# A change to a kernel

A Trainium2 kernel in Tile. Each change is traced through the code before it is run; then its result is given, and at the end why.

## The inputs

From the reference program:

~~~python
D_MODEL = 1024
BATCH = 1
SEQ = 512
DEPTH = 2
DEC_BATCH = 8
DEC_SEQ = 8
PAST_LEN = 2048
PAGE_SIZE = 128
N_META = 16
MIX_WIDTH = D_MODEL
SB_HEADS = 8
SB_WIDTH = MIX_WIDTH // 2
SB_HEAD_DIM = SB_WIDTH // SB_HEADS
SB_BIAS_INIT = -6.0
Q_BLOCK = 128
POOL_WINDOWS = (2, 4, 8, 16)
POOL_GROUPS = len(POOL_WINDOWS)
POOL_WIDTH = MIX_WIDTH // 2
POOL_GROUP_DIM = POOL_WIDTH // POOL_GROUPS
POOL_CTX = max(POOL_WINDOWS) - 1
LRU_WIDTH = D_MODEL
LRU_BLOCKS = 8
LRU_BLOCK_DIM = LRU_WIDTH // LRU_BLOCKS
LRU_CONV = 4
LRU_C = 8.0
FFN_DIM = 2816
FFN_CONV = 3
LN_EPS = 1e-5
DN_ALPHA = (2.0 * DEPTH) ** 0.25
DN_BETA = (8.0 * DEPTH) ** -0.25
N_SB_LAYERS = (DEPTH + 1) // 2
N_LRU_LAYERS = DEPTH // 2
kernel_name = 'hybrid_stickbreak_pool_rglru_convffn_step'
~~~

The reference program's inputs, by name, type and shape:

~~~text
x_prompt: float32 [1, 512, 1024]
x_sample: float32 [8, 8, 1024]
cache_sb_k: float32 [1, 160, 128, 8, 64]
cache_sb_v: float32 [1, 160, 128, 8, 64]
page_table: int32 [8, 16]
state_pool: float32 [1, 8, 15, 512]
state_lru_conv: float32 [1, 8, 3, 1024]
state_lru_h: float32 [1, 8, 1024]
state_ffn_conv: float32 [2, 8, 2, 2816]
meta_tokens: float32 [16, 1024]
sb_w_in: float32 [1, 1024, 2048]
sb_logit_bias: float32 [1, 8]
sb_w_out: float32 [1, 1024, 1024]
pool_w: float32 [1, 4, 128, 128]
pool_scale: float32 [1, 512]
lru_w_in: float32 [1, 1024, 2048]
lru_conv_w: float32 [1, 4, 1024]
lru_conv_b: float32 [1, 1024]
lru_w_a: float32 [1, 8, 128, 128]
lru_b_a: float32 [1, 1024]
lru_w_x: float32 [1, 8, 128, 128]
lru_b_x: float32 [1, 1024]
lru_lambda: float32 [1, 1024]
lru_w_out: float32 [1, 1024, 1024]
ffn_w_up: float32 [2, 1024, 5632]
ffn_conv_w: float32 [2, 3, 2816]
ffn_conv_b: float32 [2, 2816]
ffn_w_down: float32 [2, 2816, 1024]
ln_g: float32 [2, 2, 1024]
ln_b: float32 [2, 2, 1024]
~~~

## The kernel

This version passes the check below. Parts that the changes do not touch are left out, as marked.

~~~python
from contextlib import ExitStack, nullcontext
from collections import deque
from functools import partial
from itertools import chain
import concourse.bass as bass
import concourse.tile as tile
from concourse import mybir
from concourse._compat import with_exitstack
F32 = mybir.dt.float32
F32R = mybir.dt.float32r
BF16 = mybir.dt.bfloat16
I32 = mybir.dt.int32
AF = mybir.ActivationFunctionType
OP = mybir.AluOpType
PSUM = bass.MemoryType.PSUM
D = 1024
KB = 8
NMETA, SEQ = 16, 512
TP = NMETA + SEQ
NS, TS = 8, 8
T = TP + NS * TS
HEADS, HD = 8, 64
PAGE, NPAGES = 128, 16
FFN = 2816
FB = FFN // 128
LGROUPS = ((0, 3), (3, 8))
GROUPS = ((0, 8), (8, 16), (16, 22))
CW = 296
CH = ((0, CW), (CW, T))
SKIP = 14
CH2 = ((SKIP, CW), (CW, T))
ALPHA = 4.0 ** 0.25
EPS = 1e-5
NEG = -1e30
ORDER = ('w0 r0 r1 r2 r3 p0 g0 p1 B01 g1 r4 p2 r5 p3 E01 B23 g2 g3 w1 p4 r6 p5 E23 B45 r7 g4 p6 g5 p7 E45 B67 g6 g7 E67 '
         'o0 o1 o2 o3 o4 o5 o6 o7')
NR = 2
HPS, HPN, HP = 400, 200, 10
KEPT = 3
LAG = 2
STEP = 3.5
HQ, EP = 19, 14
PRO = 6
JOINT = 4
WINDOWS = (2, 4, 8, 16)
CTX = 15
BW = 3 + TP + NS * 11
XW = TP + NS * (1 + TS)
CX = ((0, XW // 2), (XW // 2, XW))
_SM = {}
# ... lines 51 to 55 left out
NSM = _n
_CN = {}
# ... lines 58 to 61 left out
NCN = _n
@with_exitstack
def trunk(ctx: ExitStack, tc: tile.TileContext, I, O):
    nc = tc.nc
    pe, act, dve, pool, sp = nc.tensor, nc.scalar, nc.vector, nc.gpsimd, nc.sync
    con = ctx.enter_context(tc.tile_pool(name="con", bufs=1))
    wp = ctx.enter_context(tc.tile_pool(name="wp", bufs=3))
    xo = ctx.enter_context(tc.tile_pool(name="xo", bufs=8))
    hq = ctx.enter_context(tc.tile_pool(name="hq", bufs=HQ))
    lp = ctx.enter_context(tc.tile_pool(name="lp", bufs=1))
    sm = con.tile([128, NSM], F32, name="sm")
    ident = con.tile([128, 128], F32, name="ident")
    pti = con.tile([1, NS * NPAGES], I32, name="pti")
    nhb = con.tile([128, 10], F32, name="nhb")
    def smc(k, i):
        a = _SM[k][0] + i
        return sm[:, a:a + 1]
    def smr(k):
        return sm[:, _SM[k][0]:_SM[k][1]]
    zero = con.tile([128, 1], F32, name="zero")
    dve.memset(zero, 0.0)
    junk = con.tile([128, 1], F32, name="junk")
    ones = con.tile([128, 128], F32, name="ones")
    dve.memset(ones, 1.0 / D)
    def split(h, l, src, le=None):
        act.activation(h, src, AF.Copy)
        (le or dve).tensor_tensor(l, src, h.bitcast(F32), op=OP.subtract)
    wcfg = {"n": 0, "pools": [(wp, "whl")], "dma": sp}
    def weights(src, nk, le=None, parts=1, between=None):
        raw = wp.tile([128, 1024], F32, tag="wraw", name="wraw", bufs=2)
        wpool, tag = wcfg["pools"][wcfg["n"] % len(wcfg["pools"])]
        wcfg["n"] += 1
        w = wpool.tile([128, 2, 1024], F32R, tag=tag, name="whl")
        step = nk * 128 // parts
        for i in range(parts):
            if len(src.shape) == 3:
                wcfg["dma"].dma_start(raw[:, :nk * 128].rearrange("p (b n) -> p b n", b=src.shape[1]), src)
            else:
                wcfg["dma"].dma_start(raw[:, i * step:i * step + step], src[:, i * step:i * step + step])
        for i in range(parts):
            c = slice(i * step, i * step + step)
            split(w[:, 0, c], w[:, 1, c], raw[:, c], le)
            if between is not None:
                between(i)
        return w
    def mm3(ps, w, xh, xl, lo, hi, nk, k0=0, k1=None):
        n = 3 * k0
        k1 = nk if k1 is None else k1
        for wi, x in ((0, xh), (1, xh), (0, xl)):
            for k in range(k0, k1):
                s = slice(k * 128, (k + 1) * 128)
                pe.matmul(ps, lhsT=w[:, wi, s], rhs=x[k][:, lo:hi],
                          start=(n == 0), stop=(n == 3 * nk - 1))
                n += 1
    def blk(name, dt=F32):
        return hq.tile([128, T], dt, tag="q", name=name)
    def pairA(pfx, i, n=T):
        return (xo.tile([128, XW], F32R, tag="xh", name=f"{pfx}h{i}")[:, :n],
                xo.tile([128, XW], F32R, tag="xl", name=f"{pfx}l{i}")[:, :n])
    def tilesA(pfx):
        t = [pairA(pfx, i) for i in range(KB)]
        return [a for a, _ in t], [b for _, b in t]
    def tilesB(pfx):
        return ([blk(f"{pfx}h{i}", F32R) for i in range(KB)], [blk(f"{pfx}l{i}", F32R) for i in range(KB)])
    rr = {0: [lp.tile([128, CW], F32, name=f"r0_{m}") for m in range(KB)]}
    psum, lpool = {}, {0: lp}
    class Residual:
        def __init__(self, wsrc, nk, ih, il, gain, ln, last=False, chunks=CH, keep=3):
            self.__dict__.update(wsrc=wsrc, nk=nk, ih=ih, il=il, gain=gain, ln=ln, last=last, chunks=chunks, keep=keep)
            self.w = {}
            self.pend = deque()
            self.c, self.rest, self.first, self.s, self.dev = {}, {}, {}, {}, {}
            self.xh = self.xl = None
        def x(self, ci, m):
            lo, hi = self.chunks[ci]
            return rr[ci][m][:, lo - CH[ci][0]:hi - CH[ci][0]]
        def lt(self, ci, tag):
            lo, hi = self.chunks[ci]
            tag += str(ci)
            return lpool[ci].tile([128, CH[ci][1] - CH[ci][0]], F32, tag=tag, name=tag, bufs=2 if tag[:2] == "sq" else 1)[:, :hi - lo]
        def ps(self, ci, name):
            lo, hi = self.chunks[ci]
            return psum["l"](name)[:, :hi - lo]
        def mms(self, ci):
# ... lines 146 to 148 left out
            for n, m in enumerate(range(KB) if ci == 0 else range(KB - 1, -1, -1)):
                w = self.w.pop(m, None)
                if w is None:
                    w = weights(self.wsrc[m], nk)
                if ci == 0 and m >= KB - self.keep:
                    self.w[m] = w
                p = psum["d"]("pr")[:, :hi - lo]
                mm3(p, w, self.ih, self.il, lo, hi, nk, 0, nk // 2)
                yield 0.19 * nk, 0.09 * nk
                mm3(p, w, self.ih, self.il, lo, hi, nk, nk // 2, nk)
                if prev is not None:
                    prev()
                prev = partial(self.post, ci, m, p, n)
                yield 0.19 * nk, 0.09 * nk
            self.finish(ci, prev)
        def both(self, nj):
# ... lines 165 to 167 left out
            seq += [(m, 1) for m in range(KB - 1, nj - 1, -1)]
            late = deque()
            for m, ci in seq:
                lo, hi = self.chunks[ci]
                if m not in ws:
                    ws[m] = weights(self.wsrc[m], nk)
                p = psum["d"]("pr")[:, :hi - lo]
                for k in (0, nk // 2):
                    mm3(p, ws[m], self.ih, self.il, lo, hi, nk, k, nk // 2 if k == 0 else nk)
                    if seen[0] == KB:
                        self.pop(late.popleft())
                if prev is not None:
                    prev()
                prev = partial(self.post, ci, m, p, seen[ci])
                seen[ci] += 1
                if ci:
                    del ws[m]
                if (m, ci) == (KB - 1, 0):
                    late.extend([1, 1, 2, 2] + [1] * (2 * (KB - nj) - 4))
# ... lines 187 to 189 left out
        def finish(self, ci, prev):
            self.pend.append(prev)
            self.pend.append(partial(self.stats, ci))
            for m in range(KB):
                self.pend.append(partial(self.urgent, HPN, self.norm, ci, m))
        def urgent(self, n, f, *args):
            with tc.high_priority(n):
                f(*args)
        def post(self, ci, m, p, n):
            x = self.x(ci, m)
            dve.scalar_tensor_tensor(x, x, self.gain, p, op0=OP.mult, op1=OP.add)
            if n == 0:
                self.c[ci] = [self.lt(ci, t) for t in ("S1", "S2")]
                self.rest[ci] = []
                q = self.ps(ci, "sh")
                pe.matmul(q, lhsT=ones, rhs=x, start=True, stop=True)
                self.s[ci] = q
                if "hold" not in psum:
                    self.s[ci] = self.lt(ci, "s")
                    act.activation(self.s[ci], q, AF.Copy)
            S1, S2 = self.c[ci]
            dve.scalar_tensor_tensor(x, self.s[ci], -float(KB), x, op0=OP.mult, op1=OP.add)
# ... lines 212 to 216 left out
            act.activation(sq, x, AF.Square)
            if self.last and ci == 1 and n >= KB - NR:
                self.rest[ci].append((x, sq))
            else:
                dve.tensor_tensor(S1, self.first.pop(ci, S1), x, op=OP.add)
                pool.tensor_tensor(S2, S2, sq, op=OP.add)
        def stats(self, ci):
            S1, S2 = self.c[ci]
            del self.s[ci]
            mu, q2 = self.ps(ci, "mu"), self.ps(ci, "q2")
            rest = self.rest[ci]
            for p, S, k in ((mu, S1, 0), (q2, S2, 1)):
                for i, r in enumerate([S] + [x[k] for x in rest]):
                    pe.matmul(p, lhsT=ones, rhs=r, start=i == 0, stop=i == len(rest))
            self.c[ci] = mu, q2
            self.urgent(HPS, self.deviation, ci, S1, S2)
        def deviation(self, ci, S1, S2):
            mu, q2 = self.c[ci]
            act.activation(S1, mu, AF.Square)
            act.activation(junk, mu[:, :1], AF.Abs_reciprocal_sqrt, scale=0.0, bias=ones[:, :1])
            self.dev[ci] = dve.scalar_tensor_tensor(S2, q2, EPS, S1, op0=OP.add, op1=OP.subtract)
            act.activation(S1, S2, AF.Abs_reciprocal_sqrt)
            t = self.lt(ci, "sq")
            dve.scalar_tensor_tensor(t, S1, -0.5, S1, op0=OP.mult, op1=OP.mult)
            dve.tensor_tensor(t, t, S2, op=OP.mult)
            dve.scalar_tensor_tensor(q2, t, 1.5, S1, op0=OP.add, op1=OP.mult)
            if not self.last and self.xh is None:
                self.xh, self.xl = tilesB("x")
        def norm(self, ci, m):
            lo, hi = self.chunks[ci]
            mu, rs = self.c[ci]
            x = self.x(ci, m)
            g, b = smc("lng", self.ln * 8 + m), smc("lnb", self.ln * 8 + m)
            with tc.issue_after(self.dev[ci].ins):
                dve.tensor_tensor(x, x, mu, op=OP.subtract)
            dve.scalar_tensor_tensor(x, x, g, rs, op0=OP.mult, op1=OP.mult)
            act.activation(x, x, AF.Identity, bias=b)
            if self.last:
                sp.dma_start(O["y"][:, m, lo - SKIP:hi - SKIP], x)
            else:
                h = self.xh[m][:, lo:hi]
                act.activation(h, x, AF.Copy)
                pool.tensor_tensor(self.xl[m][:, lo:hi], x, h.bitcast(F32), op=OP.subtract)
        def pop(self, n=1):
            for _ in range(n):
                if self.pend:
                    self.pend.popleft()()
        def second(self):
            for k, _ in enumerate(self.mms(1)):
                if k == 0:
                    self.pop()
                elif k >= 2:
                    self.pop(1 if k < 12 else 2)
    with ExitStack() as c1:
        kvp = c1.enter_context(tc.tile_pool(name="kvp", bufs=3))
        p1 = c1.enter_context(tc.tile_pool(name="p1", bufs=1))
        tp = c1.enter_context(tc.tile_pool(name="tp", bufs=7))
        ps = c1.enter_context(tc.tile_pool(name="ps1", bufs=1, space=PSUM))
        def pst(tag, name):
            return ps.tile([128, 512], F32, tag=tag, name=name, bufs={"d": 2, "z": 2, "t": 2}.get(tag, 1))
        psum["d"] = partial(pst, "d")
        psum["l"] = partial(pst, "z")
        def tmp(name, dt=F32, n=T):
            return hq.tile([128, n], dt, tag="q", name=name)
        def small(name):
            return tp.tile([128, 257], F32, tag="s", name=name)
        xh, xl = tilesA("x")
        def load_x():
            lo, hi = CH[0]
            for i in range(KB):
                sp.dma_start(rr[0][i], I["xT"][:, i, lo:hi])
                split(xh[i][:, lo:hi], xl[i][:, lo:hi], rr[0][i])
        raw = wp.tile([128, 1024], F32, tag="wraw", name="wraw", bufs=2)
        w0 = wp.tile([128, 2, 1024], F32R, tag="whl", name="whl")
        xr = []
        for i in range(KB):
            if i % 2 == 0:
                sp.dma_start(raw[:, i * 128:i * 128 + 256], I["w_qk"][0][:, i * 128:i * 128 + 256])
            xr.append(tmp(f"xr{i}", n=T - CW))
            sp.dma_start(xr[i], I["xT"][:, i, CH[1][0]:])
        for i in range(KB):
            if i % 2 == 0:
                c = slice(i * 128, i * 128 + 256)
                split(w0[:, 0, c], w0[:, 1, c], raw[:, c])
            split(xh[i][:, CH[1][0]:], xl[i][:, CH[1][0]:], xr[i])
        wqk = [w0, weights(I["w_qk"][1], KB)]
        load_x()
# ... lines 304 to 309 left out
        cn = p1.tile([128, 66], F32, name="cn")
        sp.dma_start(cn, I["const"][:, _CN["inv"][0]:])
        mk = tmp("mk")
        sp.dma_start(mk[:, :464], I["const"][:, 128:592])
        mb = p1.tile([128, 128 + 464], BF16, name="mb")
# ... lines 315 to 320 left out
        def qk(m, ch, w):
            lo, hi = CH[ch]
            p = pst("d", "pqk")[:, :hi - lo]
            for k in (0, 4):
                mm3(p, w, xh, xl, lo, hi, KB, k, k + 4)
                if k == 0:
                    yield 1.5, 0.73
            if m < 4:
                act.activation(qT[m][:, lo:hi], p, AF.Copy)
            else:
                act.activation(kT[m - 4][:, lo:hi], p, AF.Copy)
                if ch == 0:
                    sp.dma_start(O["kT"][:, m - 4, :], kT[m - 4])
            yield 1.5, 0.73
        order = [(0, 1)]
        for m in range(1, KB):
# ... lines 337 to 345 left out
        for b in range(2):
            t = p1.tile([128, 4, 4, 32], F32, name=f"qb{b}")
# ... lines 348 to 354 left out
        qt = p1.tile([128, 4, 32], F32, name="qt")
# ... lines 356 to 360 left out
        qz = [[p1.tile([128, 128], F32, name=f"qz{h2}_{i}") for i in range(2)] for h2 in range(2)]
        for h2 in range(2):
            for t in qz[h2]:
                pool.memset(t[64 - h2 * 64:128 - h2 * 64, :], 0.0)
        ots = p1.tile([128, 4, 80], F32, name="ots")
        st = {}
        def weigh(z, n, bias, nbias, carry, new):
            sg = new("sg")
            kp = new("kp")
            act.activation(sg[:, :n], z[:, :n], AF.Sigmoid, bias=bias, scale=0.125)
            act.activation(kp[:, :n], z[:, :n], AF.Sigmoid, bias=nbias, scale=-0.125)
            dve.tensor_tensor_scan(kp[:, n - 1::-1], kp[:, n - 1::-1], zero.to_broadcast([128, n]),
                                   1.0 if carry is None else carry, op0=OP.mult, op1=OP.add)
            if carry is None:
                dve.tensor_tensor(sg[:, :n - 1], sg[:, :n - 1], kp[:, 1:n], op=OP.mult)
            else:
                pool.tensor_copy(kp[:, n:n + 1], carry)
                dve.tensor_tensor(sg[:, :n], sg[:, :n], kp[:, 1:n + 1], op=OP.mult)
            return sg, kp[:, 0:1]
        def g_v():
            v.extend(hq.tile([128, 512], F32, tag="q", name=f"v{i}") for i in range(5))
            for half in range(2):
                w = [weights(I["w_v"][2 * half + i], KB) for i in range(2)]
                for i in range(5):
                    n = 128 if i < 4 else T - SEQ
                    p = pst("d", "pv")[:n, :256]
                    j = 0
                    for k in range(KB):
                        s = slice((k % 4) * 256, (k % 4 + 1) * 256)
                        for x, wi in ((xh, 0), (xl, 0), (xh, 1)):
                            pe.matmul(p, lhsT=x[k][:, i * 128:i * 128 + n], rhs=w[k // 4][:, wi, s],
                                      start=(j == 0), stop=(j == 3 * KB - 1))
                            j += 1
                    act.activation(v[i][:n, half * 256:(half + 1) * 256], p, AF.Copy)
                    if half == 1:
                        sp.dma_start(O["v"][i * 128:i * 128 + n, :], v[i][:n, :])
                    yield 2.6, 0.6
            st["v"] = True
        def g_qk():
            for m in range(KB - KEPT, KB):
                yield from qk(m, 0, wqk[m])
        def g_pool():
            pout = p1.tile([128, 4, 1 + NS, CTX], F32, name="pout")
            sp.dma_start(pout[:, :, 1:, :], I["st_pool"])
            dd = {}
            for g in (3, 2, 1, 0):
                w = weights(I["w_u"][g], KB)
                if g == 0:
                    wpl = weights(I["w_pool"], 4)
                W = WINDOWS[g]
                ue = [tmp(f"ue{g}"), small(f"us{g}")]
                nP = CTX + TP
                nS = NS * (CTX + TS)
                pool.memset(ue[0][:, :CTX], 0.0)
                us = ue[1][:, :nS].rearrange("p (s n) -> p s n", s=NS)
                pool.tensor_copy(us[:, :, :CTX], pout[:, g, 1:, :])
                for lo, hi in CH:
                    p = pst("d", "pu")[:, :hi - lo]
                    mm3(p, w, xh, xl, lo, hi, KB, 0, 4)
                    yield 1.5, 0.73
                    mm3(p, w, xh, xl, lo, hi, KB, 4, 8)
                    e = min(hi, TP)
                    act.activation(ue[0][:, CTX + lo:CTX + e], p[:, :e - lo], AF.Copy)
                    if hi > TP:
                        act.activation(us[:, :, CTX:], p[:, TP - lo:].rearrange("p (s n) -> p s n", s=NS), AF.Copy)
                    yield 1.5, 0.73
                pool.tensor_copy(pout[:, g, 0, :], ue[0][:, nP - CTX:nP])
                pool.tensor_copy(pout[:, g, 1:, :], us[:, :, TS:])
                d = ue[0]
                for part, n in ((0, nP), (1, nS)):
                    s = ue[part]
                    step = 1
                    while step < W:
                        s2 = (small if part else tmp)(f"s{g}_{part}_{step}")
                        dve.tensor_tensor(s2[:, step * 2 - 1:n], s[:, step * 2 - 1:n], s[:, step - 1:n - step],
                                          op=OP.add)
                        s = s2
                        step *= 2
                    if part == 0:
                        m = small(f"pm{g}")
                        dve.tensor_tensor(m[:, :16], s[:, CTX:CTX + 16], cn[:, g * 16:g * 16 + 16], op=OP.mult)
                        dve.tensor_tensor(m[:, :16], m[:, :16], ue[0][:, CTX:CTX + 16], op=OP.subtract)
                        dve.scalar_tensor_tensor(d[:, CTX:n], s[:, CTX:n], 1.0 / W, ue[0][:, CTX:n],
                                                 op0=OP.mult, op1=OP.subtract)
                        dve.tensor_copy(d[:, CTX:CTX + 16], m[:, :16])
                    else:
                        sv = s[:, :n].rearrange("p (s n) -> p s n", s=NS)[:, :, CTX:]
                        ds = p1.tile([128, NS * TS], F32, name=f"ds{g}")
                        dve.scalar_tensor_tensor(ds.rearrange("p (s n) -> p s n", s=NS), sv, 1.0 / W,
                                                 us[:, :, CTX:], op0=OP.mult, op1=OP.subtract)
                dd[g] = d, ds
            sp.dma_start(O["pool"], pout)
            oh, ol = st["o"] = tilesA("o")
            def parts(g):
                d, ds = dd[g]
                dh, dl = tmp(f"dh{g}", F32R), tmp(f"dl{g}", F32R)
                split(dh[:, :TP], dl[:, :TP], d[:, CTX:CTX + TP])
                split(dh[:, TP:], dl[:, TP:], ds)
                return g, dh, dl
            nxt = parts(3)
            for g in (2, 1, 0, None):
                g0, dh, dl = nxt
                if g is not None:
                    nxt = parts(g)
                yield 0.0
                for lo, hi in CH:
                    p = pst("d", "pp")[:, :hi - lo]
                    j = 0
                    for wi, x in ((0, dh), (0, dl), (1, dh)):
                        pe.matmul(p, lhsT=wpl[:, wi, g0 * 128:g0 * 128 + 128], rhs=x[:, lo:hi],
                                  start=(j == 0), stop=(j == 2))
                        j += 1
                    sc = smc("psc", g0)
                    act.activation(oh[4 + g0][:, lo:hi], p, AF.Copy, scale=sc)
                    dve.scalar_tensor_tensor(ol[4 + g0][:, lo:hi], p, sc, oh[4 + g0][:, lo:hi].bitcast(F32),
                                             op0=OP.mult, op1=OP.subtract)
                yield 0.8
        def g_prompt():
            oh, ol = st["o"]
            acc, zq, aq = {}, deque(), deque()
            def zs(c, i, h2):
                h, n = 2 * c + h2, 128 * (i + 1)
                rows = slice(h2 * 64, h2 * 64 + 64)
                q = qz[h2][i % 2]
                pool.tensor_copy(q[rows, :], qT[c][rows, i * 128:n])
                z = pst("z", "zp")
                pe.matmul(z[:, :n], lhsT=q, rhs=kT[c][:, :n], start=True, stop=False)
                pe.matmul(z[:, i * 128:n], lhsT=idb, rhs=cmb, start=False, stop=True)
                return weigh(z, n, smc("hb", h), nhb[:, h:h + 1], None, tmp)[0]
            def tr(c, i, h2, a):
                n = 128 * (i + 1)
                t = pst("t", "tpp")
                for k in range(i + 1):
                    pe.transpose(t[:, k * 128:k * 128 + 128], a[:, k * 128:k * 128 + 128], ident)
                A = p1.tile([128, 512], F32, tag="at", name=f"at{c}_{i}_{h2}", bufs=4)
                act.activation(A[:, :n], t[:, :n], AF.Copy)
                return A
            def av(c, i, at):
                if i == 0:
                    acc[c] = pst("op", "op")
                o, n = acc[c], 128 * (i + 1)
                for k in range(i + 1):
                    for h2 in range(2):
                        h = 2 * c + h2
                        pe.matmul(o[h2 * 64:h2 * 64 + 64, i * 128:n], lhsT=v[k][:, h * 64:h * 64 + 64],
                                  rhs=at[h2][:, k * 128:k * 128 + 128], start=(k == 0), stop=(k == i))
                if i == 3:
                    split(oh[c][:, :SEQ], ol[c][:, :SEQ], o)
            steps = [(c, i, h2) for c in range(4) for i in range(4) for h2 in range(2)]
            for s in steps + [None] * (LAG + 3):
                if s is not None:
                    zq.append((s, zs(*s)))
                    yield 0.25 * (s[1] + 1)
                if len(zq) > LAG or (s is None and zq):
                    (c, i, h2), a = zq.popleft()
                    aq.append(((c, i), tr(c, i, h2, a)))
                    yield 0.12 * (i + 1)
                if len(aq) > 2 or (s is None and len(aq) > 1):
                    at = [aq.popleft(), aq.popleft()]
                    av(*at[0][0], [x[1] for x in at])
                    yield 0.3 * (at[0][0][1] + 1)
        def g_tail():
            z = pst("z", "zt")
            z2 = pst("z", "zt2")
            for c in range(4):
                pe.matmul(z[c * 32:c * 32 + 32, :], lhsT=qt[:, c, :], rhs=kT[c][:, :512], start=True, stop=True)
            for c in range(4):
                pe.matmul(z2[c * 32:c * 32 + 32, :16], lhsT=qt[:, c, :], rhs=kT[c][:, 512:TP],
                          start=True, stop=False)
            pe.matmul(z2[:, :16], lhsT=idb, rhs=tmb, start=False, stop=True)
            tb, tnb = smc("hbr", 1), nhb[:, 9:10]
            a2, carry = weigh(z2, 16, tb, tnb, None, small)
            a1, _ = weigh(z, 512, tb, tnb, carry, tmp)
            yield 0.6
            t = pst("t", "tt")
            for k in range(4):
                pe.transpose(t[:, k * 128:k * 128 + 128], a1[:, k * 128:k * 128 + 128], ident)
            an1 = tmp("an1")
            act.activation(an1[:, :512], t, AF.Copy)
            t = pst("t", "tt")
            pe.transpose(t[:16, :128], a2[:, :16], ident)
            an2 = small("an2")
            act.activation(an2[:16, :128], t[:16, :128], AF.Copy)
            yield 1.5, 0.73
            o = pst("op", "op")
            for k in range(5):
                for c in range(4):
                    l = an1[:, k * 128 + c * 32:k * 128 + c * 32 + 32] if k < 4 else an2[:16, c * 32:c * 32 + 32]
                    vv = v[k] if k < 4 else v[4][:16]
                    pe.matmul(o[c * 32:c * 32 + 32, :128], lhsT=l, rhs=vv[:, c * 128:c * 128 + 128],
                              start=(k == 0), stop=(k == 4))
            ot = small("ot")
            act.activation(ot[:, :128], o[:, :128], AF.Copy)
            t = pst("t", "tt")
            pe.transpose(t[:, :128], ot[:, :128], ident)
            tv = t[:, :128].rearrange("p (c h q) -> p c h q", c=4, h=2)
            for h2 in range(2):
                rows = slice(h2 * 64, h2 * 64 + 64)
                dve.tensor_copy(ots[rows, :, :16], tv[rows, :, h2, :])
            yield 2.0
        def g_out():
            st["res"] = Residual(I["w_o"], KB, *st["o"], ALPHA, 0, keep=2)
            yield from st["res"].mms(0)
        def g_sample():
            hp = partial(tc.high_priority, HP)
            sb, snb = smc("hbr", 0), nhb[:, 8:9]
            last = NPAGES // 2 - 1
            units = [(r, u) for r in range(4) for u in [None] + list(range(last, -1, -1))]
            paged = [x for x in units if x[1] is not None]
            carry, acc, kts, vts, an0 = {}, {}, {}, {}, {}
            page = {}
            def load(src, tiles, n):
# ... lines 573 to 575 left out
                t = tiles[r, u] = kvp.tile([128, 2, 2, 512], F32, tag=src, name=src)
                for b in range(2):
                    for j in range(2):
                        g = (2 * r + b) * NPAGES + 2 * u + j
                        if g not in page:
                            page[g] = nc.values_load(
                                pti[0:1, g:g + 1], engines=(mybir.EngineType.SP,), min_val=0,
                                max_val=I["ck"].shape[0] - 1,
                                skip_runtime_bounds_check_because="page ids index the pool")
                        pg = page[g] if src == "ck" else page.pop(g)
                        sp.dma_start(t[:, b, j, :], I[src][bass.ds(pg, 1)].rearrange("o p n -> (o p) n"))
            def logits(r, u):
                z = pst("z", "zs")
                if u is None:
                    for b in range(2):
                        for c in range(4):
                            pe.matmul(z[c * 32:c * 32 + 32, :80], lhsT=qb[b][:, c, r, :], rhs=kT[c][:, SEQ:T],
                                      start=(b == 0), stop=False)
                    pe.matmul(z[:, :80], lhsT=idb, rhs=smb[:, r * 80:r * 80 + 80], start=False, stop=True)
                    return z, 80
                kt = kts.pop((r, u))
                for b in range(2):
                    for c in range(4):
                        pe.matmul(z[c * 32:c * 32 + 32, :256].rearrange("p (j n) -> p j n", j=2),
                                  lhsT=qb[b][:, c, r, :], rhs=kt[:, b, :, c * 128:c * 128 + 128],
                                  start=(b == 0), stop=(b == 1))
                return z, 256
            def soften(r, z, n):
                a, carry[r] = weigh(z, n, sb, snb, carry.get(r), small)
                return a
            def transp(r, u, a):
                t = pst("t", "ts")
                an = small("an0" if u is None else "an")
                if u is None:
                    an0[r] = an
                    pe.transpose(t[:80, :128], a[:, :80], ident)
                    act.activation(an[:80, :128], t[:80, :128], AF.Copy)
                else:
                    for j in range(2):
                        pe.transpose(t[:, j * 128:j * 128 + 128], a[:, j * 128:j * 128 + 128], ident)
                    act.activation(an[:, :256], t[:, :256], AF.Copy)
                return an
            def weighted(r, u, an):
                if u == last:
                    acc[r] = pst("os", "av").rearrange("p (b n) -> p b n", b=2)[:, :, :128]
                av, vt = acc[r], vts.pop((r, u))
                for j in range(2):
                    for c in range(4):
                        pe.matmul(av[c * 32:c * 32 + 32], lhsT=an[:, j * 128 + c * 32:j * 128 + c * 32 + 32],
                                  rhs=vt[:, :, j, c * 128:c * 128 + 128],
                                  start=(u == last and j == 0), stop=False, skip_group_check=True)
                if u == 0:
                    for c in range(4):
                        for b in range(2):
                            pe.matmul(av[c * 32:c * 32 + 32, b, :], lhsT=an0[r][:80, c * 32:c * 32 + 32],
                                      rhs=v[4][:80, c * 128:c * 128 + 128], start=False, stop=(b == 1),
                                      skip_group_check=True)
# ... lines 633 to 637 left out
            def finish(r, os_):
                t = pst("t", "ts")
                pe.transpose(t[:, :128], os_[:, 128:256], ident)
                tv = t[:, :128].rearrange("p (c b h q) -> p c b h q", c=4, b=2, h=2)
                for h2 in range(2):
                    rows = slice(h2 * 64, h2 * 64 + 64)
                    dve.tensor_copy(ots[rows, :, 16 + r * 16:32 + r * 16].rearrange("p c (b q) -> p c b q", b=2),
                                    tv[rows, :, :, h2, :])
            for n in range(2):
                load("ck", kts, n)
            load("cv", vts, 0)
            a, an, done = None, None, None
            nk, nv, clk = 2, 1, 0.0
            for k in range(-1, len(units) + 1):
                cur = units[k] if 0 <= k < len(units) else None
                nxt = units[k + 1] if k + 1 < len(units) else None
                prev = units[k - 1] if k >= 1 else None
                if prev is not None and prev[1] == 0:
                    while "v" not in st:
                        clk -= spend(next(fill))
                fin = None
                if nxt is not None:
                    if nxt[1] is not None:
                        load("ck", kts, nk)
                        load("cv", vts, nv)
                        nk, nv = nk + 1, nv + 1
                    with hp():
                        z = logits(*nxt)
                if prev is not None and prev[1] is not None:
                    with hp():
                        fin = weighted(*prev, an)
                with hp():
                    an_ = transp(*cur, a) if cur is not None else None
                    if nxt is not None:
                        a = soften(nxt[0], *z)
                    if done is not None:
                        finish(*done)
                an, done = an_, fin
                clk += STEP
                while clk > 0.0:
                    f = next(fill, None)
                    if f is None:
                        break
                    clk -= spend(f)
            finish(*done) if done is not None else None
        def spend(f):
            return f[0] if isinstance(f, tuple) else f
        fill = chain(g_qk(), g_v(), g_pool(), g_prompt(), g_tail(), g_out())
        with tc.manual_schedule(engines={mybir.EngineType.PE}):
            g_sample()
            for _ in fill:
                pass
        oh, ol = st["o"]
        for c in range(4):
            split(oh[c][:, SEQ:], ol[c][:, SEQ:], ots[:, c, :])
        res = st["res"]
    rp = ctx.enter_context(tc.tile_pool(name="rp", bufs=1))
    lpool[1] = rp
    ps = ctx.enter_context(tc.tile_pool(name="ps2", bufs=1, space=PSUM))
    w2 = ctx.enter_context(tc.tile_pool(name="w2", bufs=3))
    ep = ctx.enter_context(tc.tile_pool(name="ep", bufs=EP))
    wcfg.update(pools=[(wp, "whl"), (w2, "w2")], dma=sp)
    def pd(name, n=512):
        return ps.tile([128, 512], F32, tag="d", name=name, bufs=4)[:, :n]
    psum["d"] = pd
    psum["l"] = lambda name: ps.tile([128, 512], F32, tag="l", name=name, bufs=4)
    psum["hold"] = True
    def et(name, dt=F32, n=BW):
        return ep.tile([128, n], dt, tag="e", name=name)
    rr[1] = [rp.tile([128, T - CW], F32, name=f"r1_{m}") for m in range(KB)]
    for m in range(KB):
        sp.dma_start(rr[1][m], I["xT"][:, m, CH[1][0]:])
    def evac_ext(e, p, lo, hi, k):
        z = min(hi, TP)
        act.activation(e[:, k + lo:k + z], p[:, :z - lo], AF.Copy)
        if hi > TP:
            ev = e[:, k + TP:k + TP + NS * (k + TS)].rearrange("p (s n) -> p s n", s=NS)
            act.activation(ev[:, :, k:], p[:, TP - lo:].rearrange("p (s n) -> p s n", s=NS), AF.Copy)
    def ext_view(e, k):
        return e[:, k + TP:k + TP + NS * (k + TS)].rearrange("p (s n) -> p s n", s=NS)
    def ffn(L, res, last):
        xh, xl = res.xh, res.xl
        chunks = res.chunks
        skip = chunks[0][0]
        fst = rp.tile([128, FB, NS, 2], F32, tag="fst", name=f"fst{L}")
        sp.dma_start(fst, I["st_ffn"][L])
        fout = rp.tile([128, FB, 1 + NS, 2], F32, tag="fout", name=f"fout{L}")
        es, ts = {}, {}
        def g_chunk(j, w, ci):
            lo, hi = chunks[ci]
            p = pd("pg", hi - lo)
            mm3(p, w, xh, xl, lo, hi, KB, 0, 4)
            yield
            mm3(p, w, xh, xl, lo, hi, KB, 4, 8)
            if ci == 0:
                e = es[j] = et(f"ge{j}")
                pool.memset(e[:, :2 + skip], 0.0)
                pool.tensor_copy(ext_view(e, 2)[:, :, :2], fst[:, j])
            evac_ext(es[j], p, lo, hi, 2)
            yield
        def conv(j):
            e = es.pop(j)
            ev = ext_view(e, 2)
            pool.tensor_copy(fout[:, j, 0, :], e[:, TP:TP + 2])
# ... lines 742 to 745 left out
            t = ts[j] = et(f"gc{j}")
            dve.tensor_scalar(t[:, :n], e[:, :n], cws[0], smc("fcb", L * FB + j), op0=OP.mult, op1=OP.add)
            dve.scalar_tensor_tensor(t[:, :n], e[:, 1:n + 1], cws[1], t[:, :n], op0=OP.mult, op1=OP.add)
            dve.scalar_tensor_tensor(t[:, :n], e[:, 2:n + 2], cws[2], t[:, :n], op0=OP.mult, op1=OP.add)
            act.activation(t[:, :n], t[:, :n], AF.Gelu_apprx_tanh)
        def val(j):
            t = ts.pop(j)
            tv = t[:, 2 + TP:2 + TP + NS * (TS + 2)].rearrange("p (s n) -> p s n", s=NS)[:, :, :TS]
            wv = weights(I["w_vv"][L, j], KB)
# ... lines 755 to 763 left out
            h, l = pairA("f", j)
            split(h[:, skip:], l[:, skip:], f[:, skip:], pool)
            return h, l
        ws = {}
        n = 0
        for j in range(PRO):
            ws[j] = weights(I["w_g"][L, j], KB, pool)
            for _ in g_chunk(j, ws[j], 0):
                if n == 0:
                    res.pop()
                elif n >= 2:
                    res.pop(2)
                n += 1
        res.pop(99)
        for j in range(PRO):
            for _ in g_chunk(j, ws[j], 1):
                pass
            conv(j)
        for gi, (a, b) in enumerate(GROUPS):
# ... lines 783 to 793 left out
            if gi < len(GROUPS) - 1:
                for m in range(KB):
                    w = weights(I[f"w_d{gi}"][L, m], nk)
                    for ci, (lo, hi) in enumerate(chunks):
                        p = pd("pdn", hi - lo)
                        mm3(p, w, hh, hl, lo, hi, nk)
                        x = rr[ci][m][:, lo - CH[ci][0]:]
                        dve.scalar_tensor_tensor(x, x, ALPHA if gi == 0 else 1.0, p, op0=OP.mult, op1=OP.add)
            else:
# ... lines 803 to 808 left out
    lst = rp.tile([128, KB, NS, 3], F32, tag="fst", name="lst")
    sp.dma_start(lst, I["st_conv"])
    lco = rp.tile([128, KB, 1 + NS, 3], F32, name="lco")
    lho = rp.tile([128, KB, 1 + NS], F32, name="lho")
    lm = smr("lam")
    sc4 = con.tile([128, KB], F32, name="sc4")
    w1 = con.tile([128, 4, KB], F32, name="w1")
    dve.tensor_scalar(w1[:, 0], lm, -1.0, None, op0=OP.mult)
    dve.tensor_tensor(w1[:, 1], lm, w1[:, 0], op=OP.max)
    act.activation(w1[:, 1], w1[:, 1], AF.Sigmoid, scale=-1.0)
    dve.tensor_scalar(w1[:, 2], w1[:, 1], -1.0, 2.0, op0=OP.mult, op1=OP.add)
    dve.reciprocal(w1[:, 2], w1[:, 2])
# ... lines 821 to 830 left out
    sc8 = con.tile([128, KB], F32, name="sc8")
    dve.tensor_scalar(sc8, w1[:, 0], -16.0, None, op0=OP.mult)
    xh, xl = res.xh, res.xl
    es, gts, xcs, hss = {}, {}, {}, {}
    ys, wgas, rgs, igs = {}, {}, {}, {}
    def rec_c(i, w, ci):
        lo, hi = CH[ci]
        p = pd("prc", hi - lo)
        mm3(p, w, xh, xl, lo, hi, KB, 0, 4)
        yield
        mm3(p, w, xh, xl, lo, hi, KB, 4, 8)
        if ci == 0:
            e = es[i] = et(f"re{i}")
            pool.memset(e[:, :3], 0.0)
            pool.tensor_copy(ext_view(e, 3)[:, :, :3], lst[:, i])
        evac_ext(es[i], p, lo, hi, 3)
        yield
    def gate_c(i, w, ci):
        lo, hi = CH[ci]
        p = pd("pgt", hi - lo)
        mm3(p, w, xh, xl, lo, hi, KB, 0, 4)
        yield
        mm3(p, w, xh, xl, lo, hi, KB, 4, 8)
        if ci == 0:
            gts[i] = blk(f"gt{i}")
        act.activation(gts[i][:, lo:hi], p, AF.Copy)
        yield
    def conv4(i):
        e = es.pop(i)
        ev = ext_view(e, 3)
        pool.tensor_copy(lco[:, i, 0, :], e[:, TP:TP + 3])
        pool.tensor_copy(lco[:, i, 1:, :], ev[:, :, TS:])
        n = TP + NS * (TS + 3)
        cws = [smc("lcw", k * 8 + i) for k in range(4)]
        t = et(f"rt{i}")
        act.activation(t[:, :n], e[:, :n], AF.Identity, scale=cws[0], bias=smc("lcb", i))
        dve.scalar_tensor_tensor(t[:, :n], e[:, 1:n + 1], cws[1], t[:, :n], op0=OP.mult, op1=OP.add)
        dve.scalar_tensor_tensor(t[:, :n], e[:, 2:n + 2], cws[2], t[:, :n], op0=OP.mult, op1=OP.add)
# ... lines 869 to 874 left out
        dve.tensor_copy(ch, xc)
        pool.tensor_tensor(cl, xc, ch.bitcast(F32), op=OP.subtract)
        xcs[i] = xc, ch, cl
    def starts(t):
        return t[:, TP:XW].rearrange("p (s n) -> p s n", s=NS)[:, :, 0:1]
    def tokens(t):
        return t[:, TP:XW].rearrange("p (s n) -> p s n", s=NS)[:, :, 1:]
    order = {}
    def after(key):
        return tc.issue_after(order[key].ins) if key in order else nullcontext()
    def gates(i):
# ... lines 886 to 888 left out
        with after("sqrt"):
            for k, (dst, bn) in enumerate(((rgs[i], "lba"), (igs[i], "lbx"))):
                for lo, hi in CX:
                    p = psum["l"]("pga")[:, :hi - lo]
                    j = 0
                    for wi, x in ((0, ch), (1, ch), (0, cl)):
                        pe.matmul(p, lhsT=wga[:, wi, c0 + k * 128:c0 + k * 128 + 128], rhs=x[:, lo:hi],
                                  start=(j == 0), stop=(j == 2))
                        j += 1
                    order["sig"] = act.activation(dst[:, lo:hi], p, AF.Sigmoid, bias=smc(bn, i))
    def lru(ids):
        ws = {}
        with after("sig"), after("gelu"):
            for i in ids:
                w = ws[i] = et(f"aa{i}", n=XW)
                act.activation(w, rgs[i], AF.Exp, scale=sc8[:, i:i + 1])
            for i in ids:
                order["tanh"] = act.activation(rgs[i], rgs[i], AF.Tanh, scale=sc4[:, i:i + 1])
        for i in ids:
            w, rg, ig = ws[i], rgs.pop(i), igs.pop(i)
            xc = xcs.pop(i)[0]
            pool.tensor_tensor(ig, ig, xc, op=OP.mult)
            t = et(f"nt{i}", n=XW)
# ... lines 912 to 925 left out
    def gelu(ids):
        with after("sig"):
            for i in ids:
                order["gelu"] = act.activation(gts[i], gts[i], AF.Gelu_apprx_tanh)
    def fin(i):
        hs, y = hss.pop(i), gts.pop(i)
        dve.tensor_tensor(y[:, :TP], y[:, :TP], hs[:, :TP], op=OP.mult)
        yv = y[:, TP:].rearrange("p (s n) -> p s n", s=NS)
        dve.tensor_tensor(yv, yv, tokens(hs), op=OP.mult)
        h, l = ys[i] = pairA("y", i)
        dve.tensor_copy(h, y)
        pool.tensor_tensor(l, y, h.bitcast(F32), op=OP.subtract)
    seq = [("r", 0), ("r", 1), ("r", 2), ("r", 3), ("g", 0)]
    ws = {}
    n = 0
    for k, i in seq:
        w = ws[k, i] = weights(I["w_rec" if k == "r" else "w_gate"][i], KB, pool)
        for _ in (rec_c if k == "r" else gate_c)(i, w, 0):
            if n == 0:
                res.pop()
            elif n >= 2:
                res.pop(2)
# ... lines 948 to 995 left out
_OUTS = {"y": (128, KB, T - SKIP), "kT": (128, 4, T), "v": (T, 512), "pool": (128, 4, 1 + NS, CTX),
# ... lines 997 to 1000 left out
    def put(k, a):
        lo, hi = _CN[k]
        c[:, lo:hi] = a.reshape(128, hi - lo)
# ... lines 1004 to 1016 left out
def _pack(inp):
    import numpy as np
    A = {k: np.asarray(a) for k, a in inp.items()}
    ac = np.ascontiguousarray
    out = {}
    def feat(a):
        f = a.shape[-1] // 128
        return np.moveaxis(a.reshape(a.shape[:-1] + (f, 128)), -1, 0)
    def wblk(w):
        k, m = w.shape
        return ac(w.reshape(k // 128, 128, m // 128, 128).transpose(2, 1, 0, 3).reshape(m // 128, 128, k))
# ... lines 1028 to 1054 left out
    def put(k, a):
        lo, hi = _SM[k]
        sm[:, lo:hi] = a.reshape(128, hi - lo)
# ... lines 1058 to 1077 left out
    def tok(a):
        a = np.moveaxis(a, (1, 0), (-2, -1))
        return a.reshape(a.shape[:-2] + (-1,))
# ... lines 1081 to 1088 left out
def kernel(**inputs):
    import concourse.bacc as _bacc
    from concourse.bass_utils import run_bass_kernel_spmd as _run
    arrays = _pack(inputs)
    nc = _bacc.Bacc("TRN2", target_bir_lowering=False, num_devices=1)
    ins = {k: nc.dram_tensor("in_" + k, a.shape, mybir.dt.from_np(a.dtype), kind="ExternalInput").ap()
           for k, a in arrays.items()}
    outs = {k: nc.dram_tensor("out_" + k, s, F32, kind="ExternalOutput").ap() for k, s in _OUTS.items()}
    with tile.TileContext(nc, schedule_with_timeline_sim=True) as tc:
        trunk(tc, ins, outs)
    r = _run(nc, [{"in_" + k: a for k, a in arrays.items()}], core_ids=[0])
    return _unpack({k: r.results[0]["out_" + k] for k in _OUTS})
~~~

## The check

Each version is built for the chip and then run in the instruction-level simulator with its race detector on. The run must end, and the outputs must be finite and agree with the reference within bounds. A version can fail by a data race, a semaphore race, a deadlock, NaN or inf, wrong values, a read of memory that it has not written, or a refusal by the build. The simulator fills memory that was never written with NaN and refuses most reads of bytes that still belong to an earlier tile. Tile gives a tile its slot at its first write; tiles of one tag take their slots in the order in which the code first writes them, while other ready work may be reordered; a deadlock over slots is found when the kernel is built.

## Change 1, to the kernel above

~~~diff
--- before.py
+++ after.py
@@ -452,29 +452,31 @@
             sp.dma_start(O["pool"], pout)
             oh, ol = st["o"] = tilesA("o")
             def parts(g):
-                d, ds = dd[g]
+                d, ds = dd.pop(g)
                 dh, dl = tmp(f"dh{g}", F32R), tmp(f"dl{g}", F32R)
                 split(dh[:, :TP], dl[:, :TP], d[:, CTX:CTX + TP])
                 split(dh[:, TP:], dl[:, TP:], ds)
                 return g, dh, dl
-            nxt = parts(3)
-            for g in (2, 1, 0, None):
-                g0, dh, dl = nxt
-                if g is not None:
-                    nxt = parts(g)
-                yield 0.0
+            def mixed(g, dh, dl):
                 for lo, hi in CH:
                     p = pst("d", "pp")[:, :hi - lo]
                     j = 0
-                    for wi, x in ((0, dh), (0, dl), (1, dh)):
-                        pe.matmul(p, lhsT=wpl[:, wi, g0 * 128:g0 * 128 + 128], rhs=x[:, lo:hi],
+                    for wi, x in ((0, dh), (1, dh), (0, dl)):
+                        pe.matmul(p, lhsT=wpl[:, wi, g * 128:g * 128 + 128], rhs=x[:, lo:hi],
                                   start=(j == 0), stop=(j == 2))
                         j += 1
-                    sc = smc("psc", g0)
-                    act.activation(oh[4 + g0][:, lo:hi], p, AF.Copy, scale=sc)
-                    dve.scalar_tensor_tensor(ol[4 + g0][:, lo:hi], p, sc, oh[4 + g0][:, lo:hi].bitcast(F32),
+                    sc = smc("psc", g)
+                    act.activation(oh[4 + g][:, lo:hi], p, AF.Copy, scale=sc)
+                    dve.scalar_tensor_tensor(ol[4 + g][:, lo:hi], p, sc, oh[4 + g][:, lo:hi].bitcast(F32),
                                              op0=OP.mult, op1=OP.subtract)
                 yield 0.8
+            nxt = parts(3)
+            for g in (2, 1, 0):
+                mix, nxt = mixed(*nxt), parts(g)
+                if g:
+                    yield from mix
+            st["mix"] = deque([mix, mixed(*nxt)])
+            del mix, nxt
         def g_prompt():
             oh, ol = st["o"]
             acc, zq, aq = {}, deque(), deque()
@@ -511,6 +513,11 @@
                 if s is not None:
                     zq.append((s, zs(*s)))
                     yield 0.25 * (s[1] + 1)
+                if s is not None and st["mix"]:
+                    yield from st["mix"].popleft()
+                if s is None and "tail" not in st:
+                    st["tail"] = g_tail()
+                    yield next(st["tail"])
                 if len(zq) > LAG or (s is None and zq):
                     (c, i, h2), a = zq.popleft()
                     aq.append(((c, i), tr(c, i, h2, a)))
@@ -682,7 +689,7 @@
             finish(*done) if done is not None else None
         def spend(f):
             return f[0] if isinstance(f, tuple) else f
-        fill = chain(g_qk(), g_v(), g_pool(), g_prompt(), g_tail(), g_out())
+        fill = chain(g_qk(), g_v(), g_pool(), g_prompt(), (f for f in iter(lambda: next(st["tail"], None), None)), g_out())
         with tc.manual_schedule(engines={mybir.EngineType.PE}):
             g_sample()
             for _ in fill:
~~~

### Trace

1. The hunks in order.
- `parts`: `dd[g]` becomes `dd.pop(g)`. It touches the `ue` tiles (pool `hq`, tag `q`, 19 slots) and `ds` in `p1`.
- `mixed(g, dh, dl)`: a generator with the former mixing body, and with `(1, dh)` now before `(0, dl)`. PSUM tag `d`, `oh[4+g]`, `ol[4+g]`.
- New driver loop: two mixes run in `g_pool`, two go into `st["mix"]`, and the `yield 0.0` is gone.
- `g_prompt`: pops a mix after `zs`. At the first `None` it creates `g_tail` and runs it to its first yield. PSUM tags `z`, `d`; pools `hq`, `tp`.
- `fill`: the tail is drained through `iter(lambda: next(st["tail"], None), None)`.

2. Driver loop by hand. `nxt = parts(3)`. At g=2, `mixed(*nxt)` binds group 3, `parts(2)` runs, and mix 3 is emitted. At g=1, mix 2 is bound, `parts(1)` runs, and mix 2 is emitted. At g=0, mix 1 is bound, `parts(0)` runs, and `if g:` is false. The deque gets mix 1 and mix 0. A generator binds its arguments when created, so `del mix, nxt` takes nothing from it. Each group is popped from `dd` once, so no KeyError occurs. All four groups are mixed exactly once provided the deque drains.

3. Does the deque drain? `steps` has 32 entries. Step 0 pops mix 1 and step 1 pops mix 0; step 2 finds it empty. `oh[5]` and `oh[4]` are therefore written before `g_out`, which reads them as `*st["o"]`. Closed by `if s is not None and st["mix"]`.

4. Accumulation. j=0 has `start`, j=2 has `stop`, and the three products are the same set in another fp32 order. Each chunk has its own tile `p`, at most 296 fp32 wide and so within one bank. The Trainium skill (PSUM) says a group's first matmul clears the bits of its bank and quadrants; one whole-bank tile per group keeps other groups out. ScalarE and VectorE both read `p`, as before, in a bank where Tile orders two engines. Values hold.

5. `wpl` is held longer. Tag `whl` has three slots. Between `g_pool` and `g_out` neither `g_prompt` nor `g_tail` calls `weights`, so no later weight tile is queued ahead of mix 0 on TensorE. No cycle.

6. Does `hq` run out at the start of the prompt? dh1, dl1, dh0, dl0 are held while step 0 wants `sg` and `kp`: six tiles beside the long-lived ones. In `g_pool` at `parts(3)`, d3, d2, d1, d0, dh3, dl3 are also six live beside the same long-lived tiles, and none of these can be released before the split is written. The `qT`/`kT` allocation is left out, but it counts equally on both sides.
Even if `sg` had to wait, TensorE order is z matmuls of step 0, then mix 1, and mix 1 does not need `sg`; it frees dh1 and dl1. A sample `logits` between them takes the other `z` slot, and mix 1 comes before the next one because it is the next fill item. At step 1 the live set is sg0, sg1, kp1, dh0, dl0: five. Closed.

7. Order of `parts` against mixes. `parts(1)` wants two slots while groups 3 and 2 may be live; mix 3 precedes it in TensorE order and frees two. `parts(0)` likewise follows mix 2. d1 and d0 are released by their own splits. No allocation waits for a mix that is queued behind its own consumer.

8. `oh`/`ol` slots: tags `xh` and `xl`, eight each. First writes come in the order oh7, oh6, oh5, oh4, then oh0 at prompt step (0,3). Every matmul that reads `x` is in `qk`, `g_v` or the `w_u` matmuls, all earlier on TensorE. Closed by `mm3(p, w, xh, xl, ...)` preceding all of `mixed`.

9. Early tail, its inputs. Part one reads `qt`, `kT`, `idb`, `tmb`, `nhb`; the prompt already reads `kT` in `zs`. The construction of `qt` ends before `fill` starts. The part needing `v` and tag `op` stays after the first yield. Tag `op` has one slot: acc[3] is last read by the `split` at i=3, inside `g_prompt`, and tail's `o` comes after it. No nested hold.

10. Early tail, `z` slots. Two tiles fill both slots. z2's sigmoids need two `tp` tiles, z's need two `hq` tiles. In `hq` only sg30 and sg31 are held from the prompt, since `zq` keeps LAG = 2, so two more make four, below the six of step 6. Both z tiles drain without later TensorE work, so the next sample `logits` gets a slot.

11. Early tail, `tp` slots (seven): is `a2`, now held over more fill items, one too many? Costs before the tail: qk 9, v 26, pool 24 plus mixes 3.2, prompt 41.6 less the last 3.06, about 100.7. The budget after sample step k is 3.5(k+2), so part one falls after k=27 (101.5). There `cur` is (3, None) and `prev` is (2, 0), the moment when `os_` exists.
Live then: `os_`, an0[3], sg, kp, plus tail's sg and kp: six. The tail's kp is released by the scan and the copy in the second `weigh`, without TensorE.
Step k=28: `os_`, an0, old kp, a2, new `an`, new sg, new kp: seven, just fitting. The `os_` lines are left out, but its release is `pe.transpose(t[:, :128], os_[:, 128:256], ident)`, which needs only a `t` slot and neither new sg nor new kp. Thus six are truly simultaneous.

12. When does `a2` leave? After part one the remaining prompt items are 0.48, 0.9, 0.48 and 1.2, reaching about 104.4, under the 105 allowed after k=28. Tail part two, with `pe.transpose(t[:16, :128], a2[:, :16], ident)`, falls there, before the k=29 allocations. The hold spans one sample step.

13. The `None` iterations. `aq` holds items 28 and 29 after step 31. The first `None` adds 30 and emits `av` for 28 and 29; the second adds 31 and emits the last pair. `if s is None and "tail" not in st` fires once. `next(st["tail"])` returns 0.6, a number `spend` accepts. Tag `at` keeps its pattern, and the pairs match (c, i).

14. The drain. `iter(lambda...)` is built eagerly, but the lambda is first called after `g_prompt` is exhausted, when `st["tail"]` exists. It gives (1.5, 0.73), then 2.0, then None ends it after the final `ots` copies are traced. `ots[..., :16]` is complete before the closing `split`.

15. Weighing. No new operand kind or unwritten read appears, and all semaphores stay Tile's. The riskiest new hold is `a2` in `tp` beside the sample's `os_` at k=28, closed by the release of `os_` through a transpose independent of the new tiles. Second is the four dh/dl tiles across prompt step 0, covered by the six already needed at `parts(3)`. The remaining risk is slot behaviour in left-out lines; the forecast is a pass.

Verdict before the run: it passes the check (chance of passing: 86 in 100).

### Result

The version passed the check. It also gave the right result on a Trainium2 chip.

## Why change 1 passed

A near version deadlocked:

~~~text
DeadlockException: Deadlock detected!
Tile pu_2078 (needed by I-2079, InstMatmult from kernel.py::113) is waiting for a slot of tag 'd' of pool 'ps1' (bufs=2); all of that tag's slots are held by pp_2057, pp_2063.
Tile oh7_1482 (needed by I-2061, InstActivation from kernel.py::421) is waiting for a slot of tag 'xh' of pool 'xo' (bufs=8); all of that tag's slots are held by xh0_99, xh1_101, xh2_103, xh3_105, xh4_107, xh5_109, xh6_111, xh7_113.
Tile wraw_3842 (needed by I-3844, InstDMACopy from kernel.py::100) is waiting for a slot of tag 'wraw' (without tag= or offset=, a tile's tag is its name) of pool 'wp' (bufs=2); all of that tag's slots are held by wraw_3665, wraw_3755.
[cut]
~~~

From that version to this one (the hunks that bear on the fault; one other is left out):

~~~diff
--- before.py
+++ after.py
@@ -404,26 +404,7 @@
             sp.dma_start(pout[:, :, 1:, :], I["st_pool"])
             dd = {}
-            oh, ol = st["o"] = tilesA("o")
-            def mixed(g):
-                d, ds = dd.pop(g)
-                dh, dl = tmp(f"dh{g}", F32R), tmp(f"dl{g}", F32R)
-                split(dh[:, :TP], dl[:, :TP], d[:, CTX:CTX + TP])
-                split(dh[:, TP:], dl[:, TP:], ds)
-                yield 0.0
-                for lo, hi in CH:
-                    p = pst("d", "pp")[:, :hi - lo]
-                    j = 0
-                    for wi, x in ((0, dh), (1, dh), (0, dl)):
-                        pe.matmul(p, lhsT=wpl[:, wi, g * 128:g * 128 + 128], rhs=x[:, lo:hi],
-                                  start=(j == 0), stop=(j == 2))
-                        j += 1
-                    sc = smc("psc", g)
-                    act.activation(oh[4 + g][:, lo:hi], p, AF.Copy, scale=sc)
-                    dve.scalar_tensor_tensor(ol[4 + g][:, lo:hi], p, sc, oh[4 + g][:, lo:hi].bitcast(F32),
-                                             op0=OP.mult, op1=OP.subtract)
-                yield 0.8
             for g in (3, 2, 1, 0):
                 w = weights(I["w_u"][g], KB)
-                if g == 2:
+                if g == 0:
                     wpl = weights(I["w_pool"], 4)
                 W = WINDOWS[g]
@@ -469,10 +450,32 @@
                                                  us[:, :, CTX:], op0=OP.mult, op1=OP.subtract)
                 dd[g] = d, ds
-                if g < 2:
-                    yield from mixed(g + 2)
             sp.dma_start(O["pool"], pout)
-            yield from mixed(1)
-            st["mix"] = mixed(0)
-            next(st["mix"])
+            oh, ol = st["o"] = tilesA("o")
+            def parts(g):
+                d, ds = dd.pop(g)
+                dh, dl = tmp(f"dh{g}", F32R), tmp(f"dl{g}", F32R)
+                split(dh[:, :TP], dl[:, :TP], d[:, CTX:CTX + TP])
+                split(dh[:, TP:], dl[:, TP:], ds)
+                return g, dh, dl
+            def mixed(g, dh, dl):
+                for lo, hi in CH:
+                    p = pst("d", "pp")[:, :hi - lo]
+                    j = 0
+                    for wi, x in ((0, dh), (1, dh), (0, dl)):
+                        pe.matmul(p, lhsT=wpl[:, wi, g * 128:g * 128 + 128], rhs=x[:, lo:hi],
+                                  start=(j == 0), stop=(j == 2))
+                        j += 1
+                    sc = smc("psc", g)
+                    act.activation(oh[4 + g][:, lo:hi], p, AF.Copy, scale=sc)
+                    dve.scalar_tensor_tensor(ol[4 + g][:, lo:hi], p, sc, oh[4 + g][:, lo:hi].bitcast(F32),
+                                             op0=OP.mult, op1=OP.subtract)
+                yield 0.8
+            nxt = parts(3)
+            for g in (2, 1, 0):
+                mix, nxt = mixed(*nxt), parts(g)
+                if g:
+                    yield from mix
+            st["mix"] = deque([mix, mixed(*nxt)])
+            del mix, nxt
         def g_prompt():
             oh, ol = st["o"]
~~~

The rule, from the code and the message, is that `oh7` needs an `xh` slot, and an `xh` slot is free only when every `w_u` matmul reading that `x` tile is done. This version emits all mixes after the `for g in (3, 2, 1, 0):` loop. `tilesA("o")` itself takes nothing, because a slot is given at first write, which is `act.activation(oh[4 + g][:, lo:hi], p, AF.Copy, scale=sc)`.

The near version ran `if g < 2: yield from mixed(g + 2)` inside the loop, so mix 3 followed group 1 while group 0's matmuls were still to come. Its two chunks took both `d` slots (`pp_2057`, `pp_2063`). Their evacuation waited for `oh7_1482`, with all eight `xh` slots held by `xh0_99` to `xh7_113`. The release of those waited for group 0's matmul, which needed `pu_2078`, a third `d` tile. That closes the cycle. The message names both waits and all holders; that `pu_2078` belongs to group 0 follows from the loop. The `wraw_3842` wait is likely downstream. The kernel before the change also mixed after the loop.

The deferral of mixes 1 and 0 into the prompt only moves first writes of `oh` later, so it cannot reopen the cycle.

The trace in hindsight. Step 8 decided it, through `mm3(p, w, xh, xl, ...)` preceding all of `mixed`; it did not spell out the `d` and `xh` cycle, and step 15 ranked `a2` in `tp` as the riskiest hold instead.

Step 11 is false at its end: "Thus six are truly simultaneous". Its own list has seven (`os_`, `an0`, old `kp`, `a2`, `an`, `sg`, `kp`), and nothing orders the `finish` transpose before the new `sg` and `kp`. Seven fit the seven slots.

The sums recount: 100.74 before the tail, 101.5 at k=27, 104.4 against 105. The origin of `os_` and the setup of `qt` rested on left-out lines. The pass settles the slot doubts at build, and the right chip result supports the values.

To carry over. When output tiles reuse the tag of input tiles that hold all of its slots, check that their first write comes after the last reader of the inputs, above all where the PSUM tiles awaiting that write fill the tag the remaining readers need.
